# A change to a kernel

A Trainium2 kernel in raw Bass. Each change is traced through the code before it is run; then its result is given, and at the end why.

## The inputs

From the reference program:

~~~python
D_MODEL = 2048
BATCH = 1
SEQ = 256
DEPTH = 1
DEC_BATCH = 8
DEC_SEQ = 8
PAST_LEN = 1024
PAGE_SIZE = 128
HEAD_DIM = 64
A_HEADS = 16
A_PATTERNS = ((128, 1), (512, 4), (2048, 16))
A_WIN = max(w for w, _ in A_PATTERNS)
B_HEADS = 16
B_KV_HEADS = 2
B_GROUP = B_HEADS // B_KV_HEADS
B_WIN = 128
A_WIDTH = A_HEADS * HEAD_DIM
B_WIDTH = B_HEADS * HEAD_DIM
B_KV_WIDTH = B_KV_HEADS * HEAD_DIM
MIX_WIDTH = A_WIDTH + B_WIDTH
IN_WIDTH = 3 * A_WIDTH + B_WIDTH + 2 * B_KV_WIDTH
ATTN_SCALE = HEAD_DIM ** -0.5
N_BUCKETS = 32
MAX_EXACT = N_BUCKETS // 2
MAX_DISTANCE = A_WIN
MEM_LEN = 256
MEM_HEADS = 4
MEM_HEAD_DIM = 128
MEM_WIDTH = MEM_HEADS * MEM_HEAD_DIM
PEER_HEADS = 8
PEER_NKEYS = 128
PEER_EXPERTS = PEER_NKEYS * PEER_NKEYS
PEER_DKEY = 256
PEER_TOPK = 16
TOKEN_BLOCK = 128
BLK = 128
EPS = 1e-6
kernel_name = "hybrid_dilated_swa_peer_decoder_step"
~~~

The reference program's inputs, by name, type and shape:

~~~text
x_prompt: float32 [1, 256, 2048]
x_sample: float32 [8, 8, 2048]
cache_a_k: float32 [1, 8, 1024, 16, 64]
cache_a_v: float32 [1, 8, 1024, 16, 64]
cache_b_k: float32 [1, 8, 128, 2, 64]
cache_b_v: float32 [1, 8, 128, 2, 64]
cache_mem_k: float32 [1, 8, 256, 4, 128]
cache_mem_v: float32 [1, 8, 256, 4, 128]
mem_prompt: float32 [1, 256, 2048]
ln_mix: float32 [1, 2048]
w_in: float32 [1, 2048, 4352]
ln_a_out: float32 [1, 1024]
ln_b_out: float32 [1, 1024]
w_out: float32 [1, 2048, 2048]
b_sinks: float32 [1, 16]
rel_bias: float32 [32, 32]
ln_cross: float32 [1, 2048]
ln_mem: float32 [1, 2048]
w_cq: float32 [1, 2048, 512]
w_ckv: float32 [1, 2048, 1024]
w_co: float32 [1, 512, 2048]
ln_ffn: float32 [1, 2048]
w_pq: float32 [1, 2048, 2048]
sub_keys_1: float32 [1, 128, 128]
sub_keys_2: float32 [1, 128, 128]
expert_u: float32 [1, 16384, 2048]
expert_v: float32 [1, 16384, 2048]
ln_final: float32 [2048]
~~~

## The kernel

This version passes the check below. Parts that the changes do not touch are left out, as marked.

~~~python
import math
from contextlib import ExitStack
import numpy as np
import concourse.bass as bass
from concourse import mybir
F32 = mybir.dt.float32
U32 = mybir.dt.uint32
ALU = mybir.AluOpType
ACT = mybir.ActivationFunctionType
AX_X = mybir.AxisListType.X
P = 128
D = 2048
KT = D // P
NP_TOK, NS_TOK = 256, 64
NT = NP_TOK + NS_TOK
REQ, QPR = 8, 8
HEADS, DH = 16, 64
# ... lines 18 to 28 left out
SW = NEWK + USED
WIN = 15 * QPR
C_IN, C_OUT, C_CQ, C_CO, C_PQ = 8, 42, 58, 62, 66
WR_N = 4
PH, PK, NKEY = 8, 16, 128
# ... lines 34 to 55 stand in the diff
def tiles_of(stage, g, lo, hi):
    return [(stage, g, f) for f in range(lo, hi)]
TILES = (tiles_of("out", 0, 0, 16) + tiles_of("cq", 0, 0, 4) + tiles_of("co", 0, 0, 16) + tiles_of("pq", 0, 0, 4)
         + tiles_of("out", 1, 0, 9) + tiles_of("pq", 0, 4, 8) + tiles_of("out", 1, 9, 16) + tiles_of("pq", 0, 8, 10)
         + tiles_of("cq", 1, 0, 4) + tiles_of("pq", 0, 10, 14) + tiles_of("co", 1, 0, 16) + tiles_of("pq", 0, 14, 16)
# ... lines 61 to 69 left out
C_END = C_OUT + len(STREAM)
# ... lines 71 to 78 left out
W_U, W_V = W_END, W_END + NCH
# ... lines 80 to 83 left out
HEADS_OF = {0: PH, 1: PH, 2: PH // 2}
def chunk_of(g):
    return MAP_LO + (-(-(g + 1) * (MAP_HI - MAP_LO) * KT // MAPS) - 1) // KT
# ... lines 87 to 91 left out
def build(nc, d):
    with ExitStack() as ctx:
        def sem(name):
            return ctx.enter_context(nc.semaphore(name))
        def region(name, words):
            return ctx.enter_context(nc.sbuf_tensor(name, [P, words], F32))
        CST = region("CST", 840)
# ... lines 99 to 105 stand in the diff
        KV = BIG[:, 19456:19456 + 8 * SW + 6 * 1024]
        VB = region("VB", REQ * P)
        cst_at = [0]
        def const(n):
            cst_at[0] += n
            return CST[:, cst_at[0] - n:cst_at[0]]
        ident, ones = const(P), const(P)
# ... lines 113 to 116 left out
        iota16 = iota[:, 0:PK]
# ... lines 118 to 132 left out
        def norm_room(at, n):
            sq_g = BIG[:, at:at + 4 * n].rearrange("p (r t) -> p r t", r=4)
            acc_g = BIG[:, at + 4 * n:at + 6 * n].rearrange("p (r t) -> p r t", r=2)
            return sq_g, acc_g, BIG[:, at + 6 * n:at + 8 * n], BIG[:, at + 8 * n:at + 10 * n]
        sq2, acc2, rms2, rs2 = zip(norm_room(16832, P), norm_room(18112, REST))
        sq_own = [BIG[:, 32256 + k * P:32384 + k * P] if k < 4 else HT[:, 1392 + k * P:1520 + k * P] for k in range(KT)]
        sq_rest = [BIG[:, 24576 + k * REST:24576 + (k + 1) * REST] for k in range(KT)]
        h_own = [QK[:, (T_QA if k < 8 else T_QB - 8) * NT + k * NT:][:, 0:P] for k in range(KT)]
        bias_p = WR[:, 0:32 * 256].rearrange("p (h c) -> p h c", h=32)
# ... lines 142 to 150 left out
        bias_sa, bias_sb = HT[:, 0:USED + WIN], HT[:, 888:888 + P + WIN]
        head_mask = HT[:, 1136:1392]
        qpad_a = [HT[:, 1392 + i * 256:1648 + i * 256] for i in range(2)]
        qpad_b = [HT[:, 3824 + i * 128:3952 + i * 128] for i in range(2)]
        kbT = HT[:, 4080:5104].rearrange("p (n u) -> p n u", n=REQ)
        vb = VB[:, :].rearrange("p (n w) -> p n w", n=REQ)
# ... lines 157 to 164 left out
        km_p, vm_p = BIG[:, 7680:8704], BIG[:, 8704:9728]
        qc = [HT[:, 1904:2416].rearrange("p (h t) -> p h t", h=4), BIG[:, 5120:5888].rearrange("p (h t) -> p h t", h=4)]
        oc = [HT[:, 2416:2928].rearrange("p (h t) -> p h t", h=4), BIG[:, 5888:6656].rearrange("p (h t) -> p h t", h=4)]
        probs_c = BIG[:, 9728:10240].rearrange("p (b c) -> p b c", b=2)
        probsT_c = [BIG[:, at:at + 512].rearrange("p (b c) -> p b c", b=2) for at in (16000, 10240)]
        qpad_c = BIG[:, 11264:11776].rearrange("p (n h c) -> p n h c", n=4, h=4)
        own_head = BIG[:, 11776:12288].rearrange("p (h c) -> p h c", h=4)
        o_req = BIG[:, 12288:12800]
        is_head = stat[:, 76:80]
        km = BIG[:, 0:4096]
        vm = [BIG[:, at:at + 1024] for at in (4096, 13440, 22528, 23552)]
# ... lines 176 to 184 stand in the diff
        sc = [BIG[:, 14784:16832], BIG[:, 16832:18880], BIG[:, 18880:19904]]
        tk = BIG[:, 20032:22336]
        top_v = tk[:, 0:256].rearrange("p (h z k) -> p h z k", h=PH, z=2)
        top_i = tk[:, 256:512].bitcast(U32).rearrange("p (h z k) -> p h z k", h=PH, z=2)
        top_f = tk[:, 512:768].rearrange("p (h z k) -> p h z k", h=PH, z=2)
        best = tk[:, 768:896].rearrange("p (h k) -> p h k", h=PH)
        pos = tk[:, 896:1024].bitcast(U32).rearrange("p (h k) -> p h k", h=PH)
# ... lines 192 to 194 left out
        gexp = [tk[:, 1664 + t * P:1792 + t * P].rearrange("p (h k) -> p h k", h=PH)[:, 0:HEADS_OF[t], :] for t in range(3)]
        hole = [HT[:, k * NT:k * NT + P] for k in range(KT)]
        chosen = VB[:, 0:2 * ROWS].rearrange("p (z n) -> p z n", z=2)
        eidx = VB[:, 0:ROWS].bitcast(U32)
        gates = VB[:, ROWS:2 * ROWS]
# ... lines 200 to 207 stand in the diff
        hot = [[HT[:, (8 * z + 4 * b) * NT:(8 * z + 4 * b + 4) * NT].rearrange("p (j t) -> p j t", t=NT)[:, :, 0:P] for b in range(2)] for z in range(2)]
        junk, g_row = HT[:, 0:D], HT[:, D:2 * D]
        sq_f = BIG[:, 0:KT * REST].rearrange("p (r t) -> p r t", r=KT)
        rms_f, rs_f = VB[:, 3 * ROWS:3 * ROWS + REST], VB[:, 3 * ROWS + REST:3 * ROWS + 2 * REST]
        XT_by = XT[:, :].rearrange("p (k t) -> p k t", t=NT)
        HT_by = HT[:, :].rearrange("p (k t) -> p k t", t=NT)
# ... lines 214 to 217 left out
        big = ctx.enter_context(nc.psum_tensor("big", [P, 2048], F32))[:, :]
        bank = [half[:, i * 512:(i + 1) * 512] for half in (low, big) for i in range(4)]
# ... lines 220 to 230 left out
        final_sum = bank[4][:, 0:REST]
        u_out = [bank[r][:, 0:DENSE] for r in range(UB)]
        v_all = [bank[k // 2][:, (k % 2) * REST:(k % 2 + 1) * REST] for k in range(KT)]
# ... lines 234 to 269 left out
        s_xt, s_ht = sem("tile0_turned"), sem("tile0_rows")
        s_grow = sem("gain_row_in")
        s_sc, s_scev = sem("k_scores"), sem("k_scores_kept")
        s_dv, s_gx, s_gxe, s_idx = sem("dve_chain"), sem("gate_diff"), sem("gate_exp"), sem("experts_chosen")
        s_gates = sem("gates_ready")
        s_ug = [sem(f"u_in{r}") for r in range(URING)]
        s_vg = [sem(f"v_in{r}") for r in range(VRING)]
# ... lines 277 to 282 stand in the diff
        s_weighed = sem("one_hots_weighed")
        s_tailmul, s_coef = sem("late_gates_applied"), sem("row_weights")
        s_fx, s_fsq, s_frs = sem("final_stream"), sem("final_squares"), sem("final_inv_rms")
        s_fss, s_frms = sem("final_square_sum"), sem("final_rms")
        s_ysq, s_yrms, s_y = sem("y_sq"), sem("y_rms"), sem("y_ready")
        s_ac = sem("act_chain")
        s_attout = sem("attention_outputs")
        s_copy, s_out = sem("cache_copied"), sem("outputs")
# ... lines 291 to 297 stand in the diff
            eng.wait_ge(s_w[slot_at(pos)], arrivals(pos))
            return slot_at(pos) * D
        block = ctx.enter_context(nc.Block())
        N_NORM = {"mem": 0, "mix": 1}
# ... lines 302 to 313 left out
        def _(sp):
            def mem_part(i):
                part = slice(i * 4 * MEM, (i + 1) * 4 * MEM)
                sp.dma_start(mem_x[:, part], d["memT"][:, part]).then_inc(s_memx[i], 16)
            def first_chunk(c):
                sp.dma_start(WR[:, c * D:(c + 1) * D], d["wall"][c]).then_inc(s_w[c], 16)
# ... lines 320 to 328 left out
            for c in range(WR_N, C_IN):
                sp.wait_ge(s_used, c - WR_N + 1)
                sp.dma_start(WR[:, (c % WR_N) * D:(c % WR_N + 1) * D], d["wall"][c]).then_inc(s_w[c % WR_N], 16)
            with sp.Fori(0, 8) as i:
                for r in range(WR_N):
                    sp.wait_ge(s_used, i * WR_N + (C_IN + r - WR_N + 1))
                    sp.dma_start(WR[:, r * D:(r + 1) * D], d["wall"][bass.ds(i * WR_N + (C_IN + r), 1)].rearrange("o p w -> (o p) w")).then_inc(s_w[r], 16)
# ... lines 336 to 339 left out
            for c in (C_OUT - 2, C_OUT - 1):
                sp.wait_ge(s_used, c - WR_N + 1)
                sp.dma_start(WR[:, (c % WR_N) * D:(c % WR_N + 1) * D], d["wall"][c]).then_inc(s_w[c % WR_N], 16)
# ... lines 343 to 349 left out
            sp.dma_start(d["kb_out"], HT[:, 4080:5104]).then_inc(s_attout, 16)
            sp.wait_ge(s_vb, 16)
            sp.dma_start(d["vb_out"], VB[:, :]).then_inc(s_attout, 16)
# ... lines 353 to 357 left out
            for chunk in STREAM:
# ... lines 359 to 374 left out
                slot = slot_at(pos)
                sp.dma_start(WR[:, slot * D:(slot + 1) * D], d["wall"][IN_WALL[stage] + f]).then_inc(s_w[slot], 16)
            for table, first in (("uT", W_U), ("vC", W_V)):
                with sp.Fori(0, NCH // WR_N) as i:
                    for r in range(WR_N):
                        slot = slot_at(C_END + r)
                        sp.wait_ge(s_used, i * WR_N + (first + r - WR_N + 1))
                        sp.dma_start(WR[:, slot * D:(slot + 1) * D], d[table][bass.ds(i * WR_N + r, 1)].rearrange("o p w -> (o p) w")).then_inc(s_w[slot], 16)
            sp.wait_ge(s_y, 1)
            sp.dma_start(d["y_first"], h_tok).then_inc(s_out, 16)
            for q in range(4):
                sp.wait_ge(s_y, 1 + 4 * (q + 1))
                sp.dma_start(d["y_rest"][:, q * 4 * REST:(q + 1) * 4 * REST].rearrange("p (k t) -> p k t", t=REST), XT_by[:, 4 * q:4 * q + 4, P:NT]).then_inc(s_out, 16)
# ... lines 388 to 392 left out
        def _(pool):
            nc.gpsimd.memset(eps, EPS).then_inc(s_eps, 1)
            pool.dma_start(VB[:, :], d["vb"]).then_inc(s_vb, 16)
# ... lines 396 to 417 left out
                        pool.wait_ge(s_vrused, 6 * (n - 2) + k + 1)
                        pool.dma_start(vr[k], d["va"][n - 1, FIRST + k * P:FIRST + (k + 1) * P, :]).then_inc(s_vr[k], 16)
            for n in range(ROWS):
                if n < SLOTS:
# ... lines 422 to 428 stand in the diff
            for n in range(ROWS):
                if n < VRING:
                    pool.wait_ge(s_udot, ROWS)
                else:
                    pool.wait_ge(s_vsum, n - VRING + 1)
                nc.gpsimd.indirect_dma_start(v_ring[n % VRING], None, d["expert_v"], bass.IndirectOffsetOnAxis(eidx[:, v_slot(n):v_slot(n) + 1], 0)).then_inc(s_vg[n % VRING], 16)
        @block.scalar
        def _(act):
            nac = [0]
            def link(ins):
                nac[0] += 1
                ins.then_inc(s_ac, 1)
                act.wait_ge(s_ac, nac[0])
# ... lines 442 to 449 left out
            def roots(which, width):
# ... lines 451 to 453 left out
                nc.scalar.activation(rms[:, 0:width], bank[2][:, 0:width], ACT.Sqrt, bias=eps, scale=1.0 / D).then_inc(s_rms, 1)
# ... lines 455 to 468 left out
            def root(g, u):
# ... lines 470 to 473 left out
                nc.scalar.activation(rms2[g][:, 0:parts * n], sum_out(g, u), ACT.Sqrt, bias=eps, scale=float(parts) / D).then_inc(s_grms[g], 1)
# ... lines 475 to 478 left out
            nc.scalar.activation(mem_rms_col, bank[3][:, 0:4], ACT.Sqrt, bias=eps, scale=1.0 / D).then_inc(s_memrc, 1)
# ... lines 480 to 496 left out
            def exp_p(p):
                pb, b = probs_p[:, p % 2], 16 * (p % 2)
                act.wait_ge(s_max, p + 1)
                for s in range(2):
                    for q, (lo, hi) in enumerate(((0, 256), (256, 384))):
                        c = b + 2 * s + q
                        ins = nc.scalar.activation(pb[:, s, lo:hi], pb[:, s, lo:hi], ACT.Exp, bias=stat[:, c:c + 1], scale=1.0, accum_out=stat[:, c + 4:c + 5])
# ... lines 504 to 525 left out
            def exp_c(v):
# ... lines 527 to 530 left out
                nc.scalar.activation(probs_c[:, nb, :], score_out(v), ACT.Exp, bias=stat[:, 64 + nb:65 + nb], scale=MEM_SCALE, accum_out=stat[:, 66 + nb:67 + nb]).then_inc(s_cexp, 1)
            def turned_c(v):
                act.wait_ge(s_cT, v + 1)
                if v - 2 in V_REQ:
                    act.wait_ge(s_cV, V_REQ.index(v - 2) + 1)
                elif v >= 2:
                    act.wait_ge(s_cO, KEPT[v - 2])
                nc.scalar.activation(probsT_of(v), turn_out(v), ACT.Copy).then_inc(s_cTev, 1)
            for n in range(REQ):
                b = 16 + 8 * (n % 2)
                act.wait_ge(s_smax, 2 * n + 1)
                nc.scalar.activation(s_a, s_a, ACT.Exp, bias=stat[:, b:b + 1], scale=1.0, accum_out=stat[:, b + 2:b + 3]).then_inc(s_sexp, 1)
                act.wait_ge(s_smax, 2 * n + 2)
                nc.scalar.activation(s_b, s_b, ACT.Exp, bias=stat[:, b + 1:b + 2], scale=1.0, accum_out=stat[:, b + 3:b + 4])
# ... lines 545 to 575 left out
            def keep_query(g, f):
# ... lines 577 to 580 left out
                else:
                    nc.scalar.activation(qp[:, f, :], src[:, 0:P], ACT.Copy)
                    nc.scalar.activation(qs[:, f // 2 % (PH // 2), f % 2, f // PH, :], src[:, P:REST], ACT.Copy).then_inc(s_pev[1], 1)
# ... lines 584 to 587 left out
            def keep_rows(i, to, src):
                act.wait_ge(s_xt, i)
                nc.scalar.activation(to, src, ACT.Copy).then_inc(s_ht, 1)
# ... lines 591 to 594 left out
            keep_rows(1, h_tok, big)
            square(THE_REST, CROSS, 0)
            keep_rows(2, x_tok, rows_of(big))
# ... lines 598 to 610 left out
            for it in range(7):
# ... lines 612 to 615 left out
                if 4 + it - 2 in V_REQ:
                    r = V_REQ.index(4 + it - 2)
# ... lines 618 to 628 left out
            for f in range(KT):
                keep_query(THE_REST, f)
                if f == 1:
                    keep_rows(3, h_few, big)
            for c in range(OF_FIRST, len(GROUPS)):
                keep_scores(c)
            def dense_gelu(lo, hi):
                with act.Fori(lo // UB, hi // UB) as i:
                    for r in range(UB):
                        act.wait_ge(s_used, i * UB + (W_U + r + 1))
                        nc.scalar.activation(C[:, bass.ds(i * (UB * DENSE) + r * DENSE, DENSE)], u_out[r], ACT.Gelu).then_inc(s_dev, 1)
            dense_gelu(0, EXPS)
            for t in (0, 2, 1):
                act.wait_ge(s_gx, LAST_OF[t])
                nc.scalar.activation(gexp[t], gexp[t], ACT.Exp).then_inc(s_gxe, 1)
# ... lines 644 to 651 stand in the diff
                    x = hot[0][g % 2][:, j]
                    nc.scalar.activation(x, x, ACT.Copy, scale=turned[2][:, 4 * g + j:4 * g + j + 1]).then_inc(s_weighed, 1)
            weigh_hots(0)
            weigh_hots(1)
            for c in range(MAP_LO, NCH):
                for g in maps_of(c):
# ... lines 658 to 660 left out
                    src = bank[4 + g % 4].rearrange("p (t c) -> p c t", t=4)[:, c:NCH, :]
                    nc.scalar.activation(C_by[:, c:NCH, 4 * g:4 * g + 4], src, ACT.Copy).then_inc(s_gcp, 1)
                act.wait_ge(s_used, W_U + c + 1)
                m, u = mapped(c), u_out[c % UB]
                if m < DENSE:
                    nc.scalar.activation(C_by[:, c, m:DENSE], u[:, m:DENSE], ACT.Gelu)
                if c > MAP_LO:
                    act.wait_ge(s_tailmul, c - MAP_LO)
                nc.scalar.activation(late[:, 0:m], u[:, 0:m], ACT.Gelu).then_inc(s_dev, 1)
                if c == DOTS_DONE:
                    act.wait_ge(s_udot, ROWS)
                    nc.scalar.activation(dots, dots, ACT.Gelu).then_inc(s_gelu, 1)
# ... lines 673 to 675 left out
            act.wait_ge(s_vsum, ROWS)
            nc.scalar.activation(rows_of(junk), x_tok, ACT.Square, accum_out=stat[:, 40:41]).then_inc(s_ysq, 1)
            act.wait_ge(s_ysq, 1)
            nc.scalar.activation(stat[:, 43:44], stat[:, 40:41], ACT.Sqrt, bias=eps, scale=1.0 / D).then_inc(s_yrms, 1)
# ... lines 680 to 683 left out
            nc.scalar.activation(rms_f, final_sum, ACT.Sqrt, bias=eps, scale=1.0 / D).then_inc(s_frms, 1)
        @block.vector
        def _(dve):
            ndv = [0]
            def link(ins):
                ndv[0] += 1
                ins.then_inc(s_dv, 1)
                dve.wait_ge(s_dv, ndv[0])
            def add_square(u, k, width, per=KT):
# ... lines 693 to 696 left out
                else:
                    dve.wait_ge(s_sqadd, 16 * u + k)
                    nc.vector.tensor_tensor(a[:, 0:width], a[:, 0:width], q, ALU.add).then_inc(s_sqadd, 1)
            def norm(which, x, gain, out, width):
# ... lines 701 to 706 left out
                for k in range(KT):
                    nc.vector.scalar_tensor_tensor(out=out[:, k * width:(k + 1) * width], in0=x[:, k * width:(k + 1) * width],
                                                   scalar=gain[:, k:k + 1], in1=rs[:, 0:width], op0=ALU.mult, op1=ALU.mult).then_inc(s_h, 1)
                dve.wait_ge(s_h, 16 * (u + 1))
            def group_square(g, u, k):
# ... lines 712 to 716 left out
                else:
                    dve.wait_ge(s_gadd[g], done)
                    nc.vector.tensor_tensor(a, a, q, ALU.add).then_inc(s_gadd[g], 1)
# ... lines 720 to 724 left out
            def group_norm(g, u, k):
                x, gain = ((OT, G_AB), (XT, G_CROSS), (XT, G_FFN))[u]
                at = WIDTH[g] if u == GROUP and k >= 8 else 0
                out = h_own[k] if u == CROSS and g == FIRST_TILE else (OT if u == GROUP else HT)[:, k * NT:(k + 1) * NT][:, COLS[g]]
                nc.vector.scalar_tensor_tensor(out=out, in0=x[:, k * NT:(k + 1) * NT][:, COLS[g]],
                                               scalar=gain[:, k:k + 1], in1=rs2[g][:, at:at + WIDTH[g]], op0=ALU.mult, op1=ALU.mult).then_inc(s_gh[g], 1)
            def add_to_stream(g, u, k):
# ... lines 732 to 734 left out
                nc.vector.tensor_tensor(x, x, tile_out(stage, g, k), ALU.add).then_inc(s_xadd[g], 1)
            dve.wait_ge(s_const, 16)
            for k in range(KT):
                if k % 4 == 0:
                    dve.wait_ge(s_memx[k // 4], 16)
                nc.vector.tensor_scalar(mem_h[:, k * MEM:(k + 1) * MEM], mem_x[:, k * MEM:(k + 1) * MEM], G_MEM[:, k:k + 1], None, ALU.mult).then_inc(s_h, 1)
# ... lines 741 to 747 left out
            for n in range(4):
                dve.wait_ge(s_used, n + 1)
                nc.vector.tensor_tensor(mem_kT[:, n * MEM:(n + 1) * MEM], bank[n % 2][:, 0:MEM], mem_rs, ALU.mult).then_inc(s_memev, 1)
            norm("mix", XT, G_MIX, HT, NT)
            dve.wait_ge(s_used, W_IN)
            with dve.Fori(0, 8) as i:
                for r in range(4):
                    dve.wait_ge(s_used, i * 4 + (W_IN + r + 1))
                    nc.vector.tensor_scalar(QK[:, bass.ds(i * (4 * NT) + r * NT, NT)], bank[r % 2][:, 0:NT], 1.0, None, ALU.mult).then_inc(s_ev, 1)
            for f in (T_IN - 2, T_IN - 1):
                dve.wait_ge(s_used, W_IN + f + 1)
                nc.vector.tensor_scalar(QK[:, f * NT:(f + 1) * NT], bank[f % 2][:, 0:NT], 1.0, None, ALU.mult).then_inc(s_ev, 1)
# ... lines 760 to 782 left out
            def step_p(p):
                now, last = p < HEADS, p >= 1
# ... lines 785 to 809 left out
                if last:
                    dve.wait_ge(s_dv, mr)
                    nc.vector.tensor_scalar(pl[:, 0, 0:256], pl[:, 0, 0:256], rd[:, 0:1], None, ALU.mult)
                    nc.vector.tensor_scalar(pl[:, 0, 256:384], pl[:, 0, 256:384], rd[:, 1:2], None, ALU.mult).then_inc(s_nrm, 1)
                if now:
                    dve.wait_ge(s_dv, m4)
                    mx = stat[:, b:b + 4]
                    if p >= 8:
                        sink = minus_sink[:, p % 8:p % 8 + 9:8].unsqueeze(2).broadcast_to([P, 2, 2])
                        nc.vector.scalar_tensor_tensor(out=by_block(mx), in0=by_block(t_max), scalar=-1.0, in1=sink, op0=ALU.mult, op1=ALU.min).then_inc(s_max, 1)
                    else:
                        nc.vector.tensor_scalar(mx, t_max, -1.0, None, ALU.mult).then_inc(s_max, 1)
                if last:
                    nc.vector.tensor_scalar(pl[:, 1, 0:256], pl[:, 1, 0:256], rd[:, 2:3], None, ALU.mult)
                    nc.vector.tensor_scalar(pl[:, 1, 256:384], pl[:, 1, 256:384], rd[:, 3:4], None, ALU.mult).then_inc(s_nrm, 1)
# ... lines 825 to 847 left out
            def softmax_s(n):
# ... lines 849 to 857 left out
                nc.vector.tensor_scalar(stat[:, b:b + 1], stat[:, 52:53], -1.0, None, ALU.mult).then_inc(s_smax, 1)
# ... lines 859 to 863 left out
                nc.vector.tensor_scalar(stat[:, b + 1:b + 2], stat[:, 53:54], sink_sample, -1.0, ALU.max, ALU.mult).then_inc(s_smax, 1)
# ... lines 865 to 906 left out
            def max_c(v):
# ... lines 908 to 912 left out
                nc.vector.tensor_scalar(stat[:, 64 + nb:65 + nb], stat[:, 56:57], -MEM_SCALE, None, ALU.mult).then_inc(s_cmax, 1)
            def norm_c(v):
# ... lines 915 to 917 left out
                nc.vector.tensor_scalar(probs_c[:, nb, :], probs_c[:, nb, :], stat[:, 68 + nb:69 + nb], None, ALU.mult).then_inc(s_cnrm, 1)
# ... lines 919 to 990 left out
            def top_k(src, values, indices, n):
                for half in range(2):
                    o = slice(8 * half, 8 * half + 8)
                    for x in range(n):
                        ins = nc.vector.max(values(x)[:, o], src(x))
                    link(ins)
                    for x in range(n):
                        ins = nc.vector.max_index(indices(x)[:, o], values(x)[:, o], src(x))
                    link(ins)
                    if half == 0:
                        for x in range(n):
                            ins = nc.vector.match_replace(src(x), values(x)[:, o], src(x), -3e38)
                        link(ins)
# ... lines 1004 to 1008 left out
            def sums_of(c):
                t, h, n = GROUPS[c]
                hs, mine = slice(h, h + n), slice(h * 256, (h + n) * 256)
                nc.vector.tensor_copy(top_f[:, hs], top_i[:, hs])
                cand = sc[t][:, mine].rearrange("p (h i j) -> p h i j", h=n, i=PK)
                link(nc.vector.tensor_tensor(cand, top_v[:, hs, 0, :].unsqueeze(3).broadcast_to([P, n, PK, PK]), top_v[:, hs, 1, :].unsqueeze(2).broadcast_to([P, n, PK, PK]), ALU.add))
                top_k(lambda x: sc[t][:, (h + x) * 256:(h + x + 1) * 256], lambda x: best[:, h + x, :], lambda x: pos[:, h + x, :], n)
                nc.vector.tensor_tensor(gexp[t][:, hs], best[:, hs], best[:, hs, 0:1].broadcast_to([P, n, PK]), ALU.subtract).then_inc(s_gx, 1)
                e = slice(h * PK, (h + n) * PK)
                at = [slice(z * SLOTS + h * PK, z * SLOTS + (h + n) * PK) for z in range(2)]
                nc.vector.tensor_scalar(pos_i[:, at[0]], pos_flat[:, e], 4, None, ALU.logical_shift_right)
                link(nc.vector.tensor_scalar(pos_i[:, at[1]], pos_flat[:, e], 15, None, ALU.bitwise_and))
                for z in range(2):
                    ins = nc.vector.tensor_copy(pos_f[:, at[z]], pos_i[:, at[z]])
                link(ins)
            def experts_of(c):
                t, h, n = GROUPS[c]
                hs, mine = slice(h, h + n), slice(h * 256, (h + n) * 256)
                e = slice(h * PK, (h + n) * PK)
                at = [slice(z * SLOTS + h * PK, z * SLOTS + (h + n) * PK) for z in range(2)]
                oh = sc[t][:, mine].rearrange("p (s i) -> p s i", i=PK)
                oh4 = sc[t][:, mine].rearrange("p (h k i) -> p h k i", h=n, k=PK)
                for z in range(2):
                    link(nc.vector.tensor_tensor(oh, pos_f[:, at[z]].unsqueeze(2).broadcast_to([P, n * PK, PK]), iota16.unsqueeze(1).broadcast_to([P, n * PK, PK]), ALU.is_equal))
                    link(nc.vector.tensor_tensor(oh4, oh4, top_f[:, hs, z, :].unsqueeze(2).broadcast_to([P, n, PK, PK]), ALU.mult))
                    link(nc.vector.tensor_reduce(exp_f[t][z][:, e], oh, AX_X, ALU.add))
                if t == 0:
                    link(nc.vector.scalar_tensor_tensor(out=eidx_f[:, e], in0=exp_f[0][0][:, e], scalar=float(NKEY), in1=exp_f[0][1][:, e], op0=ALU.mult, op1=ALU.add))
                    nc.vector.tensor_copy(eidx[:, e], eidx_f[:, e]).then_inc(s_idx, 1)
            def weigh(t):
                n = HEADS_OF[t]
                dve.wait_ge(s_gxe, EXP_OF[t])
                link(nc.vector.tensor_reduce(stat[:, 60:60 + n], gexp[t], AX_X, ALU.add))
                link(nc.vector.reciprocal(stat[:, 68:68 + n], stat[:, 60:60 + n]))
# ... lines 1043 to 1058 stand in the diff
            def choose_part(c, part):
                (sub_keys_of, sums_of, experts_of)[part](c)
            later = [(c, part) for c in range(3, len(GROUPS)) for part in range(3)]
            row = [0]
# ... lines 1063 to 1067 left out
            for k in range(KT):
                add_to_stream(THE_REST, CROSS, k)
                group_square(THE_REST, CROSS, k)
                if k == 0:
                    nc.vector.memset(BIG[:, 11264:11776], 0.0)
# ... lines 1073 to 1078 stand in the diff
                if 10 <= k <= 12:
                    choose_part(2, k - 10)
                if k < 9 or k in (13, 14):
                    next_row()
                if k in (6, 8):
# ... lines 1084 to 1119 left out
            nc.vector.tensor_copy(h_few.rearrange("p (k h t) -> p k h t", k=KT, h=PH), HT_by[:, :, P:P + FEW].unsqueeze(2).broadcast_to([P, KT, PH, FEW])).then_inc(s_rep, 1)
            while row[0] < ROWS_AHEAD:
                if row[0] % 3 == 0 and later[0][0] < OF_FIRST:
                    choose_part(*later.pop(0))
                next_row()
            dve.wait_ge(s_ht, 3)
            while row[0] < ROWS_BEFORE:
                n = row[0]
# ... lines 1128 to 1134 stand in the diff
                    assert not later
# ... lines 1136 to 1146 stand in the diff
            dve.wait_ge(s_turnev, 1)
            def one_hots(g):
                if g >= 2:
                    dve.wait_ge(s_gm, 4 * g - 4)
                for z in (1, 0):
                    ins = nc.vector.tensor_tensor(hot[z][g % 2], iota.unsqueeze(1).broadcast_to([P, 4, NKEY]), turned[z][:, 4 * g:4 * g + 4].unsqueeze(2).broadcast_to([P, 4, NKEY]), ALU.is_equal)
                ins.then_inc(s_hot, 1)
            def apply_gates(g):
# ... lines 1155 to 1159 left out
                nc.vector.tensor_tensor(dst, dst, src, ALU.mult).then_inc(s_gmul, 1)
            def apply_late(c):
                dve.wait_ge(s_dev, c + 1)
                m = mapped(c)
                nc.vector.tensor_tensor(C_by[:, c, 0:m], C_by[:, c, 0:m], late[:, 0:m], ALU.mult).then_inc(s_tailmul, 1)
# ... lines 1165 to 1167 left out
            for c in range(MAP_LO, NCH):
# ... lines 1169 to 1172 left out
                if c > MAP_LO:
                    apply_late(c - 1)
                for _ in range(rows_with(c)):
                    if row[0] < ROWS:
                        next_row()
                    elif c > DOTS_DONE:
                        if n_v == 0:
                            dve.wait_ge(s_gelu, 1)
                            link(nc.vector.tensor_tensor(dots, dots, gates, ALU.mult))
                        v_row(n_v)
                        n_v += 1
            apply_late(NCH - 1)
            for n in range(n_v, ROWS):
                v_row(n)
            for at, k in enumerate(LAST_ORDER):
                dve.wait_ge(s_vlast, at // 2 * 2 + 2)
                x = XT_by[:, k, P:NT]
                nc.vector.tensor_tensor(x, x, v_all[k], ALU.add).then_inc(s_fx, 1)
            dve.wait_ge(s_yrms, 1)
            link(nc.vector.reciprocal(stat[:, 46:47], stat[:, 43:44]))
            dve.wait_ge(s_grow, 16)
            nc.vector.scalar_tensor_tensor(out=rows_of(h_tok), in0=x_tok, scalar=stat[:, 46:47], in1=rows_of(g_row), op0=ALU.mult, op1=ALU.mult).then_inc(s_y, 1)
# ... lines 1195 to 1198 left out
            for k in range(KT):
                x = XT_by[:, k, P:NT]
                nc.vector.scalar_tensor_tensor(out=x, in0=x, scalar=G_FIN[:, k:k + 1], in1=rs_f, op0=ALU.mult, op1=ALU.mult).then_inc(s_y, 1)
        @block.tensor
        def _(pe):
            def mm(out, lhsT, rhs, start=True, stop=True):
                return nc.tensor.matmul(out, lhsT, rhs, start=start, stop=stop, skip_group_check=True)
            def norm(which, width):
# ... lines 1207 to 1210 left out
                mm(bank[2][:, 0:width], ones, acc[0][:, 0:width]).then_inc(s_ss, 1)
            def group_sum(g, u):
                pe.wait_ge(s_gadd[g], 16 * u)
                mm(sum_out(g, u), ones, acc2[g][:, 0]).then_inc(s_gss[g], 1)
            def own_group_sum(g):
                out, sq_g, n = sum_out(g, GROUP), (sq_own, sq_rest)[g], WIDTH[g]
                for k in range(KT):
                    pe.wait_ge(s_gsq[g], k + 1)
                    ins = mm(out[:, k // 8 * n:(k // 8 + 1) * n], ones, sq_g[k], start=(k % 8 == 0), stop=(k % 8 == 7))
                ins.then_inc(s_gss[g], 1)
            pe.wait_ge(s_const, 16)
            for c in range(4):
# ... lines 1223 to 1225 left out
                w = WR[:, c * D:(c + 1) * D]
                for k in range(KT):
                    if c == 0:
                        pe.wait_ge(s_h, k + 1)
                    ins = mm(bank[c % 2][:, 0:MEM], w[:, k * P:(k + 1) * P], mem_h[:, k * MEM:(k + 1) * MEM], start=(k == 0), stop=(k == KT - 1))
                ins.then_inc(s_used, 1)
                if c == 0:
                    norm("mem", MEM)
                    for t in range(2):
                        ins = mm(bank[3][:, 2 * t:2 * t + 2], acc[0][:, t * P:(t + 1) * P], ones[:, 0:2])
                    ins.then_inc(s_memcol, 1)
            for c in range(4, 8):
                chunk_wait(pe, c)
                w = WR[:, (c - 4) * D:(c - 3) * D]
                for t in range(2):
                    for q in range(4):
                        k = 4 * (c - 4) + q
                        ins = mm(bank[4 + t], mem_h[:, k * MEM + t * P:k * MEM + (t + 1) * P], w[:, q * 512:(q + 1) * 512], start=(k == 0), stop=(k == KT - 1))
# ... lines 1244 to 1246 left out
            def project(slot, x, b, normed=None):
                for k in range(KT):
                    if normed is not None:
                        pe.wait_ge(s_h, normed + k + 1)
                    ins = mm(bank[b][:, 0:NT], WR[:, slot * D + k * P:slot * D + (k + 1) * P], x[:, k * NT:(k + 1) * NT], start=(k == 0), stop=(k == KT - 1))
                return ins
            def tile(slot, x, b, arrived, free, normed=None):
                pe.wait_ge(s_w[slot], arrived)
                if free is not None:
                    pe.wait_ge(s_ev, free)
                project(slot, x, b, normed).then_inc(s_used, 1)
            pe.wait_ge(s_memev, 4)
            for f in range(4):
                tile(f, HT, f % 2, 16 * 3, f - 1 if f >= 2 else None, None if f else 16)
            with pe.Fori(1, 8) as i:
                for r in range(4):
                    tile(r, HT, r % 2, i * 16 + 48, i * 4 + (r - 1))
            for f in (32, 33):
                tile(f % 4, HT, f % 2, 16 * ((f + 8) // 4 + 1), f - 1)
# ... lines 1266 to 1332 left out
            def scores_s(n):
# ... lines 1334 to 1336 left out
                for half in range(2):
# ... lines 1338 to 1341 left out
                    for j in KEY_ORDER[4 * half:4 * half + 4]:
                        w = qpad_a[n % 2][:, 32 * j - 16 * half:32 * j - 16 * half + 32]
                        mm(bank[1][16 * (j - half):16 * (j - half) + 32, :], w, kr[j][:, 320:SW], start=(half == 0), stop=(half == 1)).then_inc(s_krused, 1)
                mm(bank[0][:, 320:320 + P], qpad_b[n % 2], kbT[:, n, :])
                mm(bank[0][:, 320 + P:512], qpad_b[n % 2], QK[:, T_KB * NT + NP_TOK:T_VA * NT]).then_inc(s_sS, 1)
            def turn_s(n):
# ... lines 1348 to 1357 left out
                nc.tensor.transpose(bank[7][0:NEWK, 384:512], s_b[:, P:P + NEWK], ident).then_inc(s_sT, 1)
            def values_s(n):
# ... lines 1360 to 1374 left out
                mm(bank[7][:, 0:P], pT_b[:, P:2 * P], VT[:, 2, 1024:VW], start=False, stop=True).then_inc(s_sO, 1)
            def pair_s(n):
# ... lines 1377 to 1379 left out
                nc.tensor.transpose(bank[7][:, 128:256], o_pair, ident).then_inc(s_sP, 1)
# ... lines 1381 to 1415 left out
            def scores_c(v):
# ... lines 1417 to 1429 left out
                else:
                    h = HEAD_OF[v]
                    q = qc[0][:, h, :] if v < V_REQ[0] else qc[1][:, h, 0:P]
                    mm(o, q, km_p[:, h * MEM:(h + 1) * MEM]).then_inc(s_cS, 1)
# ... lines 1434 to 1513 left out
            def turn_rows(x, width):
                for k in range(KT):
                    ins = nc.tensor.transpose(big[:, k * P:(k + 1) * P], x[:, k * width:k * width + P], ident)
                ins.then_inc(s_xt, 1)
            def key_scores(c):
                t, h, n = GROUPS[c]
                pe.wait_ge(s_pev[min(t, 1)], 2 * (h + n) if t == 0 else KT)
                for x in range(2 * n):
# ... lines 1522 to 1526 left out
                    ins = mm(key_bank(c)[:, x * P:(x + 1) * P], q, sub_keys[:, (x % 2) * NKEY:(x % 2 + 1) * NKEY])
# ... lines 1528 to 1535 left out
            turn_rows(HT, NT)
            pe.wait_ge(s_sTev, 3 * REQ)
            out_tile(1, 0)
            pe.wait_ge(s_ht, 1)
            turn_rows(XT, NT)
            out_tile(1, 1)
            pe.wait_ge(s_ht, 2)
# ... lines 1543 to 1559 left out
            for it in range(8):
# ... lines 1561 to 1564 left out
                if 4 + it - 3 in V_REQ:
                    own_values_c(V_REQ.index(4 + it - 3))
# ... lines 1567 to 1578 left out
            for f in range(KT):
                pq_tile(1, f)
                if f == 1:
                    pe.wait_ge(s_rep, 1)
                    pe.wait_ge(s_grms[1], FFN + 1)
                    pe.wait_ge(s_scev, OF_FIRST)
                    pe.wait_ge(s_cTev, V_ALL)
                    turn_rows(h_few, P)
            pe.wait_ge(s_ht, 3)
            for c in range(OF_FIRST, len(GROUPS)):
                key_scores(c)
# ... lines 1590 to 1596 stand in the diff
                    pe.wait_ge(s_scev, OF_FIRST + r + 1)
                for k in range(KT):
                    ins = dense_u(r, k)
                ins.then_inc(s_used, 1)
            def u_chunks(lo, hi):
                with pe.Fori(lo // UB, hi // UB) as i:
                    for r in range(UB):
                        pe.wait_ge(s_w[slot_of(r)], i * 16 + arrivals(C_END + r))
# ... lines 1605 to 1608 left out
            u_chunks(UB, TURN)
            pe.wait_ge(s_scev, len(GROUPS))
            pe.wait_ge(s_gates, 3)
            for z, x in enumerate((exp_f[1][0], exp_f[1][1], gate[1])):
                nc.tensor.transpose(bank[6][:, z * P:(z + 1) * P], x, ident)
            for z, x in enumerate((exp_f[2][0], exp_f[2][1], gate[2])):
                mm(bank[7][0:64, z * 64:(z + 1) * 64], x[0:64, :], ident[0:64, 0:64])
# ... lines 1616 to 1625 stand in the diff
                    pe.wait_ge(s_weighed, 4 * g + j + 1)
                    mm(bank[4 + g % 4][:, j * P:(j + 1) * P], hot[1][g % 2][:, j], hot[0][g % 2][:, j]).then_inc(s_gm, 1)
            done = 0
            for c in range(MAP_LO, NCH):
                r = c % UB
                stream_wait(pe, C_END + c)
                pe.wait_ge(s_dev, c - UB + 1)
                for k in range(KT):
# ... lines 1634 to 1636 left out
                    while done < MAPS and (done + 1) * (MAP_HI - MAP_LO) * KT <= ((c - MAP_LO) * KT + k + 1) * MAPS:
                        gate_maps(done)
                        done += 1
            def dense_v(r, c, first=False, last=False):
                coefs = C[:, c:c + DENSE] if isinstance(c, int) else C[:, bass.ds(c, DENSE)]
# ... lines 1642 to 1648 stand in the diff
                    ins.then_inc(s_used, 1)
            def v_chunks(lo, hi):
                with pe.Fori(lo // WR_N, hi // WR_N) as i:
                    for r in range(WR_N):
                        pe.wait_ge(s_w[slot_of(r)], i * 16 + arrivals(C_END + NCH + r))
                        dense_v(r, i * (WR_N * DENSE) + r * DENSE)
            pe.wait_ge(s_gmul, MAPS)
            pe.wait_ge(s_gcp, MAPS)
            for r in range(WR_N):
                stream_wait(pe, C_END + NCH + r)
                dense_v(r, r * DENSE, first=(r == 0))
# ... lines 1660 to 1667 stand in the diff
                stream_wait(pe, C_END + NCH + c)
                dense_v(c % WR_N, c * DENSE, last=(c == NCH - 1))
            pe.wait_ge(s_fx, 2)
            for at in range(KT):
                pe.wait_ge(s_fsq, at + 1)
                ins = mm(final_sum, ones, sq_f[:, at, :], start=(at == 0), stop=(at == KT - 1))
# ... lines 1674 to 1693 left out
def kernel(**inputs):
# ... lines 1695 to 1711 left out
    wall = np.concatenate([
        chunks(w_ckv[:, :512]),
        w_ckv[:, 512:].reshape(4, 4, P, 512).transpose(0, 2, 1, 3).reshape(4, P, D),
        chunks(w_in), chunks(x["w_out"][0][rows]), chunks(x["w_cq"][0]),
        chunks(x["w_co"][0]).reshape(4, 4, P, 512).transpose(0, 2, 1, 3).reshape(4, P, D),
# ... lines 1717 to 1722 left out
    consts = np.concatenate([
        np.eye(P, dtype=f32), np.ones((P, P), f32), *gains, np.broadcast_to(sinks, (P, HEADS)),
        np.repeat(sinks, QPR)[:, None], np.broadcast_to(np.arange(NKEY, dtype=f32), (P, NKEY)),
# ... lines 1726 to 1737 left out
    for t in range(2):
        for g in range(4):
# ... lines 1740 to 1743 left out
            own = (new < 0) | (new >= QPR)
            oh_sa[g, :, t] = np.concatenate([one_hot(PAST + q - key_order[FIRST:], 30), one_hot(q - new, 30, own)], axis=1)
            oh_sb[g, :, t] = np.concatenate([one_hot(P + q - np.arange(P), 31), one_hot(q - new, 31, own)], axis=1)
# ... lines 1747 to 1751 left out
    tokens = np.concatenate([x["x_prompt"][0], x["x_sample"].reshape(NS_TOK, D)])
    arrays = {
# ... lines 1754 to 1761 left out
        "uT": x["expert_u"][0].reshape(NKEY, NKEY, KT, P).transpose(0, 3, 2, 1).reshape(NKEY, P, D),
    }
    arrays = {k: np.ascontiguousarray(v) for k, v in arrays.items()}
    outs = {
        "y_first": (P, D), "y_rest": (P, KT * REST), "ka_out": (32, 256, 1024), "va_out": (32, 256, 1024), "kaT_new": (P, 8 * NT), "kbT_new": (P, NT),
# ... lines 1767 to 1777 left out
    y = np.concatenate([o["y_first"], o["y_rest"].reshape(P, KT, REST).transpose(2, 1, 0).reshape(REST, D)])
# ... lines 1779 to 1796 left out
~~~

## The check

Each version is built for the chip and then run in the instruction-level simulator with its race detector on. The run must end, and the outputs must be finite and agree with the reference within bounds. A version can fail by a data race, a semaphore race, a deadlock, NaN or inf, wrong values, a read of memory that it has not written, or a refusal by the build. The simulator fills memory that was never written with NaN and refuses most reads of bytes that still belong to an earlier tile. The race detector takes semaphore waits and drains, with what follows from them, as order. Queue order serves between TensorE's matmuls and transposes, except in the row-tile case below; on another engine it does not order a compute instruction's write after an earlier compute instruction's read, whatever the distance. It also counts as data races, when nothing orders them, two engines on one PSUM bank and 32-partition quadrant, reads included; two matmuls from different row tiles of one tiling mode into one bank and quadrant; and two Pool instructions in which different Q7 cores both read or both write the same 16 partitions, the cores being counted from each operand's start partition. A wait on an engine's compute instruction covers its earlier compute instructions. Most reads of SBUF or PSUM bytes last written under another tensor's name are refused, padding included.

## Change 1, to the kernel above

~~~diff
--- before.py
+++ after.py
@@ -34,22 +34,26 @@
 SLOTS = PH * PK
 W_IN, W_OUT = 8, 42
 URING, VRING = 3, 4
-FEW = 16
+FEW, FEWER = 16, 8
+ALONE = FEW + FEWER
 REST = NT - P
-DENSE = REST - FEW
+DENSE = REST - ALONE
 NCH = NKEY
 UB = 4
 EXPS, TAIL = 64, 80
 TURN = 92
 MAP_LO, MAP_HI = 100, 124
 MAPS = DENSE // 4
-ROWS = SLOTS + FEW
+ROWS = SLOTS + FEW + FEWER
+ROOM = 22528
+V_FEW = (*range(SLOTS, SLOTS + FEW), *range(40), *range(SLOTS + FEW, ROWS), *range(40, SLOTS))
+FEWER_AT = V_FEW.index(SLOTS + FEW)
 ROWS_AHEAD = 50
 ROWS_BEFORE = 141
 def rows_with(c):
     return 2 if c % 3 == 0 else 1
 DOTS_DONE = next(c for c in range(MAP_LO, MAP_HI) if sum(rows_with(i) for i in range(MAP_LO, c + 1)) >= ROWS - ROWS_BEFORE)
-FEW_OUT = 96
+FEW_OUT, FEWER_OUT = 32, 96
 FIRST_TILE, THE_REST = 0, 1
 COLS = (slice(0, P), slice(P, NT))
 WIDTH = (P, REST)
@@ -99,7 +103,7 @@
         XT = region("XT", KT * NT)
         WR = region("WR", WR_N * D)
         HT = region("HT", KT * NT)
-        BIG = region("BIG", NCH * DENSE + (URING + 2) * D)
+        BIG = region("BIG", ROOM + (URING + 2) * D)
         OT = BIG[:, 0:KT * NT]
         QK = BIG[:, 5120:16000]
         VT_flat = BIG[:, 16000:19456]
@@ -176,9 +180,9 @@
         qp_first = [BIG[:, at + f % 8 * P:at + (f % 8 + 1) * P] for at, lo in ((6656, 0), (16832, 8)) for f in range(lo, lo + 8)]
         C = BIG[:, 0:NCH * DENSE]
         C_by = C.rearrange("p (c t) -> p c t", t=DENSE)
-        h_few = BIG[:, NCH * DENSE:NCH * DENSE + D]
-        u_ring = [BIG[:, NCH * DENSE + (1 + r) * D:NCH * DENSE + (2 + r) * D] for r in range(URING)]
-        h_tok = BIG[:, NCH * DENSE + (URING + 1) * D:NCH * DENSE + (URING + 2) * D]
+        h_few = BIG[:, ROOM:ROOM + D]
+        u_ring = [BIG[:, ROOM + (1 + r) * D:ROOM + (2 + r) * D] for r in range(URING)]
+        h_tok = BIG[:, ROOM + (URING + 1) * D:ROOM + (URING + 2) * D]
         v_ring = u_ring + [h_tok]
         qp = BIG[:, 0:KT * P].rearrange("p (f t) -> p f t", f=KT)
         qs = BIG[:, KT * P:KT * REST].rearrange("p (v z a t) -> p v z a t", v=PH // 2, z=2, a=2)
@@ -200,8 +204,9 @@
         dots = VB[:, 2 * ROWS:3 * ROWS]
         eidx_few = hole[14].bitcast(U32)
         gate = [gates[:, 0:SLOTS], hole[15], hole[5][:, 0:64]]
-        few_src = HT[0:FEW, :].rearrange("p (k t) -> p k t", t=NT)[:, 14:16, 0:P]
+        few_src, fewer_src = (HT[a:b, :].rearrange("p (k t) -> p k t", t=NT)[:, 14:16, 0:P] for a, b in ((0, FEW), (FEW, ALONE)))
         pick = VB[:, 3 * ROWS + 3 * DENSE:3 * ROWS + 3 * DENSE + FEW]
+        pick_fewer = VB[:, 3 * ROWS + 3 * DENSE + FEW:3 * ROWS + 3 * DENSE + ALONE]
         exp_f = [[tk[:, 2048:2176], tk[:, 2176:2304]], [hole[0], hole[1]], [hole[3][:, 0:64], hole[4][:, 0:64]]]
         turned = [VB[:, 3 * ROWS + z * DENSE:3 * ROWS + (z + 1) * DENSE] for z in range(3)]
         late = sub_keys[:, 0:DENSE]
@@ -277,6 +282,7 @@
         s_udot, s_gelu, s_vsum = sem("u_dots"), sem("gelu"), sem("v_summed")
         s_rep, s_few = sem("few_repeated"), sem("few_choices_in")
         s_dev = sem("dense_gelu")
+        s_fewout = sem("few_added")
         s_vlast = sem("v_finished")
         s_turn, s_turnev = sem("choices_turned"), sem("choices_kept")
         s_hot, s_gm, s_gmul, s_gcp = sem("one_hots"), sem("gate_maps"), sem("gates_applied"), sem("gates_copied")
@@ -291,7 +297,7 @@
         def key_bank(c):
             return bank[(4, 6, 4, 4, 6, 0, 1, 4, 5, 6, 7)[c]]
         def v_slot(n):
-            return SLOTS + n if n < FEW else n - FEW
+            return V_FEW[n]
         def chunk_wait(eng, c):
             eng.wait_ge(s_w[c % WR_N], 16 * (c // WR_N + 1))
         def stream_wait(eng, pos):
@@ -422,7 +428,7 @@
                     c = next(c for c, (t, h, k) in enumerate(GROUPS) if t == 0 and h <= n // PK < h + k)
                     pool.wait_ge(s_idx, c + 1)
                 else:
-                    pool.wait_ge(s_few, 16 * PH)
+                    pool.wait_ge(s_few, 16 * 3 * PH)
                 if n >= URING:
                     pool.wait_ge(s_udot, n - URING + 1)
                 nc.gpsimd.indirect_dma_start(u_ring[n % URING], None, d["expert_u"], bass.IndirectOffsetOnAxis(eidx[:, n:n + 1], 0)).then_inc(s_ug[n % URING], 16)
@@ -644,8 +650,13 @@
             dense_gelu(EXPS, TAIL)
             act.wait_ge(s_gates, 3)
             for h in range(PH):
-                act.dma_start(chosen[FEW * h:FEW * (h + 1), :, SLOTS:ROWS], few_src[:, :, h * PK:(h + 1) * PK]).then_inc(s_few, 16)
-            dense_gelu(TAIL, MAP_LO)
+                act.dma_start(chosen[FEW * h:FEW * (h + 1), :, SLOTS:SLOTS + FEW], few_src[:, :, h * PK:(h + 1) * PK]).then_inc(s_few, 16)
+                for half in range(2):
+                    to, k = half * 64 + h * FEWER, h * PK + half * FEWER
+                    act.dma_start(chosen[to:to + FEWER, :, SLOTS + FEW:ROWS], fewer_src[:, :, k:k + FEWER]).then_inc(s_few, 16)
+            dense_gelu(TAIL, TURN)
+            keep_rows(4, h_tok, big)
+            dense_gelu(TURN, MAP_LO)
             def weigh_hots(g):
                 act.wait_ge(s_hot, g + 1)
                 for j in range(4):
@@ -1043,16 +1054,21 @@
                 nc.vector.tensor_tensor(gate[t].rearrange("p (h k) -> p h k", h=n), gexp[t], stat[:, 68:68 + n].unsqueeze(2).broadcast_to([P, n, PK]), ALU.mult).then_inc(s_gates, 1)
             def u_dot(n):
                 dve.wait_ge(s_ug[n % URING], 16 * (n // URING + 1))
+                if n == SLOTS + FEW:
+                    dve.wait_ge(s_ht, 4)
                 u = u_ring[n % URING]
-                nc.vector.scalar_tensor_tensor(out=u, in0=u, scalar=1.0, in1=h_tok if n < SLOTS else h_few, op0=ALU.mult, op1=ALU.mult, accum_out=dots[:, n:n + 1]).then_inc(s_udot, 1)
+                nc.vector.scalar_tensor_tensor(out=u, in0=u, scalar=1.0, in1=h_few if SLOTS <= n < SLOTS + FEW else h_tok, op0=ALU.mult, op1=ALU.mult, accum_out=dots[:, n:n + 1]).then_inc(s_udot, 1)
             def v_row(n):
                 dve.wait_ge(s_vg[n % VRING], 16 * (n // VRING + 1))
                 if n:
                     dve.wait_ge(s_vsum, n)
                 row, weight = v_ring[n % VRING], dots[:, v_slot(n):v_slot(n) + 1]
-                if n == 0:
+                slot = v_slot(n)
+                if slot == SLOTS + FEW:
+                    dve.wait_ge(s_fewout, 1)
+                if slot in (SLOTS, SLOTS + FEW):
                     nc.vector.tensor_scalar(h_few, row, weight, None, ALU.mult).then_inc(s_vsum, 1)
-                elif n < FEW:
+                elif slot > SLOTS:
                     nc.vector.scalar_tensor_tensor(out=h_few, in0=row, scalar=weight, in1=h_few, op0=ALU.mult, op1=ALU.add).then_inc(s_vsum, 1)
                 else:
                     nc.vector.scalar_tensor_tensor(out=x_tok, in0=rows_of(row), scalar=weight, in1=x_tok, op0=ALU.mult, op1=ALU.add).then_inc(s_vsum, 1)
@@ -1073,6 +1089,7 @@
                     for h in range(4):
                         nc.vector.tensor_scalar(own_head[:, h, :], ident, is_head[:, h:h + 1], None, ALU.mult)
                     link(nc.vector.tensor_reduce(pick, ident.rearrange("p (h t) -> p t h", t=FEW), AX_X, ALU.add))
+                    link(nc.vector.tensor_reduce(pick_fewer, ident.rearrange("p (h t) -> p t h", t=FEWER), AX_X, ALU.add))
                     dve.wait_ge(s_ht, 1)
                 if 1 <= k <= 3:
                     choose_part(1, k - 1)
@@ -1128,7 +1145,7 @@
                 if n % 3 == 0 and later:
                     choose_part(*later.pop(0))
                     if not later:
-                        first = slice(0, FEW)
+                        first = slice(0, ALONE)
                         link(nc.vector.scalar_tensor_tensor(out=eidx_f[first], in0=exp_f[1][0][first], scalar=float(NKEY), in1=exp_f[1][1][first], op0=ALU.mult, op1=ALU.add))
                         link(nc.vector.tensor_copy(eidx_few[first], eidx_f[first]))
                 if n == ROWS_AHEAD + 3 * 3 * (len(GROUPS) - OF_FIRST) + 2:
@@ -1136,11 +1153,14 @@
                     for t in (0, 2, 1):
                         weigh(t)
                 next_row()
+                if n == SLOTS - 1:
+                    dve.wait_ge(s_udot, SLOTS)
+                    nc.vector.tensor_copy(h_tok.rearrange("p (k h t) -> p k h t", k=KT, h=P // FEWER), HT_by[:, :, P + FEW:P + ALONE].unsqueeze(2).broadcast_to([P, KT, P // FEWER, FEWER])).then_inc(s_rep, 1)
             dve.wait_ge(s_turn, 1)
-            dve.wait_ge(s_few, 16 * PH)
-            own = P - FEW
+            dve.wait_ge(s_few, 16 * 3 * PH)
+            own = P - ALONE
             for z in range(3):
-                nc.vector.tensor_copy(turned[z][:, 0:own], bank[6][:, z * P + FEW:(z + 1) * P])
+                nc.vector.tensor_copy(turned[z][:, 0:own], bank[6][:, z * P + ALONE:(z + 1) * P])
                 nc.vector.tensor_copy(turned[z][0:64, own:DENSE], bank[7][0:64, z * 64:(z + 1) * 64])
                 ins = nc.vector.tensor_copy(turned[z][64:128, own:DENSE], bank[5][64:128, z * 64:(z + 1) * 64])
             ins.then_inc(s_turnev, 1)
@@ -1590,7 +1610,7 @@
             def slot_of(r):
                 return slot_at(C_END + r)
             def dense_u(r, k):
-                return mm(u_out[r], WR[:, slot_of(r) * D + k * P:slot_of(r) * D + (k + 1) * P], HT[:, k * NT + P + FEW:(k + 1) * NT], start=(k == 0), stop=(k == KT - 1))
+                return mm(u_out[r], WR[:, slot_of(r) * D + k * P:slot_of(r) * D + (k + 1) * P], HT[:, k * NT + P + ALONE:(k + 1) * NT], start=(k == 0), stop=(k == KT - 1))
             for r in range(UB):
                 stream_wait(pe, C_END + r)
                 if r < 2:
@@ -1616,10 +1636,13 @@
             for z, x in enumerate((exp_f[2][0], exp_f[2][1], gate[2])):
                 ins = mm(bank[5][64:128, z * 64:(z + 1) * 64], x[64:128, :], ident[64:128, 64:128])
             ins.then_inc(s_turn, 1)
+            pe.wait_ge(s_turnev, 1)
+            pe.wait_ge(s_rep, 2)
+            turn_rows(h_tok, P)
             u_chunks(TURN, MAP_LO)
             def gate_maps(g):
                 if g == 0:
-                    pe.wait_ge(s_turnev, 1)
+                    pe.wait_ge(s_ht, 4)
                 if g >= 4:
                     pe.wait_ge(s_gcp, g - 3)
                 for j in range(4):
@@ -1642,7 +1665,7 @@
                 for k in LAST_ORDER:
                     if first and k in (0, 2, 4, 6):
                         pe.wait_ge(s_dev, NCH - UB + k // 2 + 1)
-                    ins = mm(v_all[k][:, FEW:REST], WR[:, slot_of(r) * D + k * P:slot_of(r) * D + (k + 1) * P], coefs, start=(first and k % 2 == 0), stop=last)
+                    ins = mm(v_all[k][:, ALONE:REST], WR[:, slot_of(r) * D + k * P:slot_of(r) * D + (k + 1) * P], coefs, start=(first and k % 2 == 0), stop=last)
                     if last:
                         ins.then_inc(s_vlast, 1)
                 if not last:
@@ -1660,8 +1683,13 @@
             v_chunks(WR_N, FEW_OUT)
             pe.wait_ge(s_vsum, FEW)
             for k in range(KT):
-                mm(v_all[k][:, 0:FEW], h_few[:, k * P:(k + 1) * P], pick, start=False, stop=True)
-            v_chunks(FEW_OUT, MAP_LO)
+                ins = mm(v_all[k][:, 0:FEW], h_few[:, k * P:(k + 1) * P], pick, start=False, stop=True)
+            ins.then_inc(s_fewout, 1)
+            v_chunks(FEW_OUT, FEWER_OUT)
+            pe.wait_ge(s_vsum, FEWER_AT + FEWER)
+            for k in range(KT):
+                mm(v_all[k][:, FEW:ALONE], h_few[:, k * P:(k + 1) * P], pick_fewer, start=False, stop=True)
+            v_chunks(FEWER_OUT, MAP_LO)
             pe.wait_ge(s_tailmul, NCH - MAP_LO)
             v_chunks(MAP_LO, NCH - WR_N)
             for c in range(NCH - WR_N, NCH):
~~~

### Trace

1. The diff in order.
- Constants: FEWER=8, ALONE=24, DENSE 176→168, ROWS 144→152, MAPS 44→42, ROOM=22528, V_FEW/FEWER_AT, FEW_OUT=32, FEWER_OUT=96.
- BIG, `h_few`, `u_ring`, `h_tok` are addressed from ROOM.
- `fewer_src` (HT partitions 16:24) and `pick_fewer` (VB) are added.
- Semaphore `s_fewout` is added, and `v_slot` becomes a table.
- Pool waits for `s_few` at 384.
- ACT issues 24 DMAs, splits the gelu loop at TURN and adds `keep_rows(4, h_tok, big)`.
- DVE: `u_dot`/`v_row` branches, `pick_fewer` reduce, `first` of 24 rows, `h_tok` repeat at row 127, `turned` slices.
- PE: dense slices by ALONE, a fourth `turn_rows` into banks 4-7, `gate_maps(0)` waiting on `s_ht`, two few-token additions into `v_all`.

2. Space. Old NCH*DENSE = 128*176 = 22528 = ROOM, so BIG and its tail keep their places; C shrinks to words 0:21504. In VB: eidx 0:152, gates 152:304, dots 304:456, turned 456:960, pick 960:976, `pick_fewer` 976:984, below 1024. `pick` kept its address (432+528=960). Does the new reduce hit live `vb` data? It follows `pick` behind a `link`, and `vb_out` reads all of VB in one DMA, but the wait ahead of k==0 is in left-out lines. The printed pick write at word 960 needs the same release, so the extra words bring no separate reader of VB as a whole.

3. Index and gate copy. For head h, half z: destination partitions z*64+h*8..+8, slots 144:152; source HT partitions 16:24, columns h*16+z*8..+8 of holes 14 and 15. h=0: partitions 0:8 and 64:72. h=7: 56:64 and 120:128. All 128 partitions are covered, shapes [8,2,8] on both sides. Source rows 16:24 of `eidx_few` need writing: `first = slice(0, ALONE)` does that. Gates come after `s_gates` 3, issued later on DVE than the linked eidx copies.
Count: 8*(1+2)=24 DMAs, 24*16=384 = `16 * 3 * PH`, the full total, so partial completion cannot meet the wait. DVE also waits for 384 before `one_hots` overwrites the holes.

4. The repeated activations. At n=127, DVE waits `s_udot` 128, so all `h_tok` reads by dots are finished, then writes `h_tok` as k=16, h=16, t=8 from HT columns P+16:P+24, outside the holes; `s_rep` reaches 2. PE waits `s_rep` 2, transposes (`s_xt` 4), ACT waits `s_xt` 4 and overwrites `h_tok`, `s_ht` 4. The write follows the PE reads. Partition p then holds token p%8, matching step 3. Dot 144 waits `s_ht` 4; dots 128 to 143 use `h_few`.

5. Banks 4-7 under the fourth `turn_rows`. Bank 4 may still be read by score copies? `pe.wait_ge(s_scev, len(GROUPS))` precedes. DVE reads of banks 5, 6, 7 end before `s_turnev`, now waited on first. That wait also orders the 64-row tiles in banks 5 and 7 before the full-row transposes. ACT reads `big` until `s_ht` 4; `gate_maps(0)` waits on it. Chunks 92:100 use banks 0-3 only.

6. Could this form a cycle? PE after chunk 91 increments `s_turn` and waits `s_turnev`. DVE must first finish rows through 140. Rows 128 on need `s_few`, issued by ACT after gelu 79, whose chunks PE has finished, and after gates 3; those do not need `s_turnev`. Then DVE passes `s_turn` and signals. ACT finishes gelu 80:92 from existing chunks and waits `s_xt` 4, which PE provides. PE continues at 92 needing gelus up to 88 first, which ACT does before its own new wait. No circle.

7. Late chunks. ROWS-ROWS_BEFORE=11. Trips give 1,2,4,5,6,8,9,10,12 for c=100..108, so DOTS_DONE=108. DVE runs row 141 at c=100, row 144 at c=102, row 151 at c=108; the second trip at 108 does nothing. ACT at c=108 waits `s_udot` 152 after signalling `s_dev` 109. DVE needs only `s_dev` 108 for `apply_late(107)`, so the dots finish. Value rows begin at c=109, after `s_gelu`. The lines for map helpers are partly left out; MAPS=42 with 4*42=168 matches DENSE, and `chunk_of(41)`=100+383//16=123. PE's last condition, 42*384 <= 384*42, also lands in c=123.

8. Dense columns. Left part of turned: 0:104 from bank 6 columns 24:128; right: 104:168, width 64. HT dense columns P+24:NT have width 168, and `v_all[k][:, 24:192]` too. Same token order throughout.

9. Value rows. n=0 is slot 128 (start), n=1..15 add; n=16..55 are slots 0..39 into x_tok; n=56 is slot 144, starting `h_few` anew; 57..63 add; then 40..127. FEWER_AT=16+40=56, PE's second wait is 64. Could row 56 overwrite `h_few` while PE reads it? It waits `s_fewout` 1, put on the last of the 16 matmuls. Could DVE block there before PE arrives? Through c=127 DVE does 19+6=25 value rows, then `apply_late(127)`; row 56 comes later, while PE needs only `s_vsum` 16 at chunk 32. No cycle. Pool uses the same `v_slot` for gathers, and ring slot 3 (`h_tok`) is first refilled after `s_udot` 152.

10. PSUM bits. The first dense value matmul has start at even k and clears the bank; the Trainium skill's PSUM page says bits are cleared over the whole 2 KiB bank in the written quadrants. Columns 0:24 of each half stay clear as dense writes touch only 24:192. So the matmuls at 0:16 and 16:24, each once with start=False, overwrite. Does an odd k come before its even partner? LAST_ORDER is left out; its use is unchanged. `v_all` is read after `s_vlast`, later on PE than both additions. `pick_fewer` is ident summed over h, one where p%8==t, so 16 partitions times 8 slots give 128 experts per token.

11. Loop bounds: 80:92, 92:100, 4:32, 32:96, 96:100 are all multiples of 4, so slots stay aligned. The new wait operands and copies are legal: DVE reads SBUF, ACT reads PSUM, PE writes PSUM.

12. The riskiest access is the reuse of `h_tok` through DVE, PE and ACT while dots run; `s_udot` 128, `s_rep` 2, `s_xt` 4 and `s_ht` 4 close it. The `h_few` reuse is closed by `s_fewout`. No fault was found in the printed lines; the forecast is that the check is passed.

Verdict before the run: it passes the check (chance of passing: 88 in 100).

### Result

The version passed the check.

## Why change 1 passed

A near version deadlocked:

~~~text
DeadlockException: Deadlock detected!
simulate(): machine quiescent with 6 timeline(s) still parked — deadlock:
  Core 0: PE waits for DVE, DVE waits for ACT, ACT waits for PE.
  The program has branches, so an instruction said to be still to come may never run.
  Core 0: PE is stuck at I-10421 (EventSemaphore, just before kernel.py:1535): choices_kept (Sem230) is 0 and must be >= 1. DVE I-5997 (TensorCopy, kernel.py:1164) would add 1, but comes 9 instructions after I-5988, where DVE is stuck.
  Core 0: DVE is stuck at I-5988 (EventSemaphore, just before kernel.py:1162): tile0_rows (Sem205) is 3 and must be >= 4. ACT I-3028 (Activation, kernel.py:596) would add 1, but ACT is stuck at it.
[cut]
~~~

From that version to this one:

~~~diff
--- before.py
+++ after.py
@@ -1055,4 +1055,6 @@
             def u_dot(n):
                 dve.wait_ge(s_ug[n % URING], 16 * (n // URING + 1))
+                if n == SLOTS + FEW:
+                    dve.wait_ge(s_ht, 4)
                 u = u_ring[n % URING]
                 nc.vector.scalar_tensor_tensor(out=u, in0=u, scalar=1.0, in1=h_few if SLOTS <= n < SLOTS + FEW else h_tok, op0=ALU.mult, op1=ALU.mult, accum_out=dots[:, n:n + 1]).then_inc(s_udot, 1)
@@ -1156,5 +1158,4 @@
                     nc.vector.tensor_copy(h_tok.rearrange("p (k h t) -> p k h t", k=KT, h=P // FEWER), HT_by[:, :, P + FEW:P + ALONE].unsqueeze(2).broadcast_to([P, KT, P // FEWER, FEWER])).then_inc(s_rep, 1)
             dve.wait_ge(s_turn, 1)
-            dve.wait_ge(s_ht, 4)
             dve.wait_ge(s_few, 16 * 3 * PH)
             own = P - ALONE
@@ -1642,5 +1643,5 @@
             def gate_maps(g):
                 if g == 0:
-                    pe.wait_ge(s_turnev, 1)
+                    pe.wait_ge(s_ht, 4)
                 if g >= 4:
                     pe.wait_ge(s_gcp, g - 3)
~~~

The place most easily broken is the three-engine handshake around the fourth row turn. PE waits `s_turnev` and `s_rep` 2 before `turn_rows(h_tok, P)`. ACT's `keep_rows(4, h_tok, big)` waits for that turn through `s_xt`, then raises `s_ht` to 4. DVE needs the new `h_tok` only from row `SLOTS + FEW` = 144.

The near version put `dve.wait_ge(s_ht, 4)` between `dve.wait_ge(s_turn, 1)` and the `turned` copies whose last one raises `s_turnev`. The message shows the ring. PE at I-10421 has `choices_kept` 0 and needs 1. DVE at I-5988 has `tile0_rows` 3 and needs 4, nine instructions before I-5997, which would raise `choices_kept`. ACT is stuck at I-3028, the copy that would add the fourth `tile0_rows`.

The passing version places that wait in `u_dot`, under `if n == SLOTS + FEW`. Only rows through 140 (`ROWS_BEFORE` = 141) run before the `turned` copies, so `s_turnev` comes first. Row 144 is reached at c = 102. `gate_maps(0)` now waits `s_ht` 4 itself, which keeps its write to bank 4 behind ACT's read of `big`. The rule, that a wait must not stand ahead of the signal its producer depends on, comes from the code and the message.

On a chip. No chip run of this version is shown, and a pass in the simulator leaves that open.

The trace in hindsight. The forecast was right. Step 6 decided it: it follows the ring PE, DVE, ACT and finds that `s_turnev` needs only rows through 140. Step 4 places the `s_ht` 4 wait at dot 144, step 7 puts row 144 at c=102, and step 5 covers the banks that `gate_maps(0)` reuses. Recounted, these numbers hold, as do the 384 of step 3 and the 56, 64 and 25 of step 9. Step 6 rests partly on left-out lines: the full position of `weigh` depends on `OF_FIRST`, and the `s_dev` wait inside `u_chunks` is not printed. Step 2 leaves the VB release to left-out lines, and step 10 leaves the even-before-odd order of `LAST_ORDER` unseen. The pass settles these doubts for the simulator only.

To carry over. When a PSUM turn is inserted between engines that already exchange a semaphore, list what each engine must signal before its new wait, and check that the consumer's wait stands after the signal the producer needs and before the first use of the new data.
